# A change to a kernel

A Trainium2 kernel in raw Bass. Each change is traced through the code before it is run; then its result is given, and at the end why.

## The inputs

From the reference program:

~~~python
D_MODEL = 1024
BATCH = 1
SEQ = 256
DEPTH = 2
GRID_W = 64
CTX_LEN = 256
HEAD_DIM = 64
FOURIER_GROUPS = 4
FOURIER_GROUP_CH = 64
FOURIER_W = FOURIER_GROUPS * FOURIER_GROUP_CH
G_HEADS = 8
G_KV = 2
G_GROUP = G_HEADS // G_KV
W_HEADS = 4
W_KV = 2
W_GROUP = W_HEADS // W_KV
WINDOW = 128
Q_BLOCK = 128
N_BRANCH = 3
SPLIT_SIZES = (FOURIER_W,
               G_HEADS * HEAD_DIM, G_KV * HEAD_DIM, G_KV * HEAD_DIM,
               W_HEADS * HEAD_DIM, W_KV * HEAD_DIM, W_KV * HEAD_DIM,
               N_BRANCH * D_MODEL)
IN_W = sum(SPLIT_SIZES)
ROPE_THETA = 10000.0
N_EXPERTS = 16
CAPACITY_FACTOR = 2
EXPERT_FF = D_MODEL
EPS = 1e-6
NEG_INF = -1e30
DEPTH_2 = 1
CHUNK = 64
GLA_HEADS = 4
GLA_DK = 64
GLA_DV = 128
GLA_INNER = GLA_HEADS * GLA_DV
GLA_RANK = 16
GLA_GATE_NORM = 16.0
SSD_HEADS = 8
SSD_P = 64
SSD_N = 64
SSD_GROUPS = 2
SSD_INNER = SSD_HEADS * SSD_P
SSD_CONV_DIM = SSD_INNER + 2 * SSD_GROUPS * SSD_N
CONV_K = 3
D_MIX = GLA_INNER + SSD_INNER
def setup_inputs(seed=0):
    out = dict(first_inputs(seed))
    for name, value in second_inputs(seed + 1).items():
        if name != "x":
            out[name + "_2"] = value
    return out
def setup_inputs(seed=0):
    import zlib
    import numpy as np
    out = dict(_drawn_inputs(seed))
    spreads = {}
    factors = {'b_ada': 3.889,
     'norm1_g': 3.868,
     'q_norm_g': 8.0,
     'k_norm_g': 8.0,
     'sink': 8.0,
     'norm2_g': 2.735,
     'conv_b_2': 5.67,
     'gla_bg_f_2': 4.813,
     'gla_bg_b_2': 4.282,
     'd_skip_2': 4.48}
    for name, (base, spread) in spreads.items():
        noise = np.random.default_rng([zlib.crc32(name.encode()), seed]).standard_normal(out[name].shape)
        drawn = base * np.exp(spread * noise) if base else spread * noise
        out[name] = __import__('jax').numpy.asarray(drawn.astype(out[name].dtype))
    for name, factor in factors.items():
        out[name] = (out[name] * factor).astype(out[name].dtype)
    return out
~~~

## The kernel

This version passes the check below. Parts that the changes do not touch are left out, as marked.

~~~python
from contextlib import ExitStack
import numpy as np
import concourse.bass as bass
from concourse import mybir
F32 = mybir.dt.float32
ACT = mybir.ActivationFunctionType
ALU = mybir.AluOpType
AX = mybir.AxisListType.X
P = 128
D = 1024
KD = D // P
KH = KD // 2
SEQ = 256
TILES = 4
# ... lines 15 to 17 left out
HD = 64
EPS = 1e-6
RING = 4
POOL = 4
# ... lines 22 to 28 left out
CONST = {}
def constants():
    parts, at = [], 0
# ... lines 32 to 42 left out
    norm = 1 / np.sqrt(SEQ * HD)
# ... lines 44 to 54 left out
    inv = np.float32(10000.0) ** (-np.arange(0, 32, 2, dtype=np.float32) / np.float32(32))
# ... lines 56 to 65 left out
        half = 1 << (l - 1)
# ... lines 67 to 87 left out
        before = self.holder.get(r)
# ... lines 89 to 97 left out
def build(nc: bass.Bass, A, out):
    with ExitStack() as ctx:
# ... lines 100 to 108 left out
        S = Sems()
        X = sb("x_tokens", TILES, D)
        ring = sb("weight_ring", RING, SLOT)
        const = sb("const", sum(n for _, n in CONST.values()))
        gate_rows = sb("gate_rows", 4, 512)
# ... lines 114 to 125 left out
        small = sb("small", 176)
        banks = [ctx.enter_context(nc.psum_tensor(f"bank{i}", [P, 512], F32)) for i in range(2 * POOL)]
        pool_banks = {"D": banks[:POOL], "A": banks[POOL:]}
        def bank_of(pool, n):
            return pool_banks[pool][(n - 1) % POOL]
        def C(name, *dims):
            at, n = CONST[name]
# ... lines 133 to 136 left out
        def area(at, *dims):
            n = int(np.prod(dims))
            v = arena[:, at:at + n]
            if len(dims) == 2:
                v = v.rearrange("p (a b) -> p a b", a=dims[0])
            if len(dims) == 3:
                v = v.rearrange("p (a b c) -> p a b c", a=dims[0], b=dims[1])
            return v
        ident = C("ident")
        zero = small[:, 0:1]
        flag, flag_a = small[:, 2:3], small[:, 3:4]
        ones = small[:, 1:2]
        ss, inv, rstd = small[:, 4:8], small[:, 8:12], small[:, 12:16]
# ... lines 150 to 199 left out
        for at, ap in ((0, A["norm_mix_pre_2"][0]), (8, A["norm_ffn_pre_2"][0]), (16, A["c_2"][0]), (24, A["c_ctx_2"]),
                       (32, A["b_mod_2"][0]), (80, A["conv_b_2"][0]), (86, A["gla_bg_f_2"][0]), (88, A["gla_bg_b_2"][0])):
# ... lines 202 to 245 left out
        silu_z = area(7168, 2, 512)
# ... lines 247 to 268 left out
        lev_tmp = area(16896, 512)
# ... lines 270 to 281 left out
        intra = area(15872, 2, 512)
        prod2 = area(13824, 512)
# ... lines 284 to 291 stand in the diff
        ff_silu = area(19968, 2, SEQ)
        rows2 = sb("gla_ssd_gains", 648)
        gla_gain, ssd_gain, skip_gain = rows2[:, 0:128], rows2[:, 128:640], rows2[:, 640:648]
        wg = vec_in.rearrange("p (d h) n -> p d (h n)", d=2)
        dt_bias, neg_a = small[0:16, 100:101], small[0:16, 101:102]
# ... lines 297 to 314 left out
        def pe_block2(pe, T, next_slot, release, turn, turn_streams, turn_half, bank, dense, broadcast_gate):
# ... lines 316 to 326 left out
            def level(keys, queries, cross):
                for par in range(2):
# ... lines 329 to 331 left out
                    for t in range(2):
                        for blk in range(2):
                            at = (2 * t + blk) * P
# ... lines 335 to 385 left out
            own = own_tokens()
# ... lines 387 to 488 left out
            for h in range(8):
# ... lines 490 to 497 left out
                                       XS[:, j, h * HD:h * HD + HD], start=(j == 0), stop=(j == 1))
# ... lines 499 to 520 stand in the diff
                ru = next_slot()
                pe.wait_ge(S(f"slot_landed{ru}"), due(f"slot_landed{ru}", 16))
                for blk in range(min(4, (D_FF - c0) // P)):
                    pe.wait_ge(S("freeD"), due("freeD"))
                    b = bank_of("D", T.n["freeD"])
                    for n, r in enumerate((rg, ru)):
                        for k in range(KD):
                            mm = pe.matmul(b[:, n * SEQ:n * SEQ + SEQ], slot_view(r)[:, k, blk * P:blk * P + P], h3T[:, k, :],
                                           start=(k == 0), stop=(k == KD - 1))
                    mm.then_inc(S("fullD"), 1)
                    if c0 == 0 and blk == 0:
                        ff_first.append(T.n["freeD"])
                release("D", 2)
            pe.wait_ge(S("ffT_ready"), due("ffT_ready", FB))
            for n in range(2):
                pe.wait_ge(S("freeD"), due("freeD"))
                b0 = bank_of("D", T.n["freeD"])
# ... lines 538 to 543 stand in the diff
                    for t in range(2):
# ... lines 545 to 549 left out
                    pieces = 1
# ... lines 551 to 557 stand in the diff
            modulate_stream(4, 0, hT)
            for t in range(2):
                dve.tensor_scalar(X[:, t, :], xg_rows[:, t, :], fin[:, 12 + 2 * t:13 + 2 * t], None, ALU.mult).then_inc(S("x1_ready"), 1)
# ... lines 561 to 564 left out
                dve.tensor_copy(x_raw[:, blk, :], b[:, :]).then_inc(S("freeD"), 1)
# ... lines 566 to 572 left out
                dve.tensor_scalar(xbc[:, blk, :], x_raw[:, blk, :], tap(1, 1), None, ALU.mult).then_inc(S("dve_step"), 1)
# ... lines 574 to 603 left out
            dve.tensor_scalar(dt_raw[0:16, :], b[0:16, :], dt_bias, None, ALU.add).then_inc(S("freeD"), 1)
# ... lines 605 to 609 left out
            dve.tensor_copy(lr_rows[0:32, :], b[0:32, :]).then_inc(S("freeD"), 1)
# ... lines 611 to 617 left out
                dve.tensor_scalar(qc[:, blk, :], b[:, 0:SEQ], SCALE, None, ALU.mult).then_inc(S("freeD"), 1)
# ... lines 619 to 622 left out
                dve.tensor_scalar(gates[:, n, :], b[:, :], vecs[:, 2, 86 + n:87 + n], None, ALU.add).then_inc(S("freeD"), 1)
# ... lines 624 to 630 left out
            dve.tensor_scalar(neg_a, neg_a, -1.0, None, ALU.mult).then_inc(S("dve_step"), 1)
            dve.wait_ge(S("dve_step"), due("dve_step"))
            dve.tensor_scalar(a_rows[0:16, :], dt_rows[0:16, :], neg_a, None, ALU.mult).then_inc(S("dve_step"), 1)
# ... lines 634 to 639 left out
                dve.tensor_tensor_scan(c[:, 1:257], a, a, 0.0, ALU.add, ALU.min).then_inc(S("dve_step"), 1)
                dve.wait_ge(S("dve_step"), due("dve_step"))
            lat, cx = cum_s[0:16, 0:257], cum_s[0:16, 257:514]
            dve.tensor_copy(decays[0:16, 0, :], lat[:, 1:257]).then_inc(S("dve_step"), 1)
            dve.wait_ge(S("dve_step"), due("dve_step"))
            dve.tensor_scalar(decays[0:16, 1, :], lat[:, 0:256], lat[:, 256:257], -1.0, ALU.subtract, ALU.mult).then_inc(S("dve_step"), 1)
            dve.wait_ge(S("dve_step"), due("dve_step"))
            dve.tensor_scalar(decays[0:16, 2, :], cx[:, 1:257], cx[:, 256:257], -1.0, ALU.subtract, ALU.mult).then_inc(S("dve_step"), 1)
            dve.wait_ge(S("dve_step"), due("dve_step"))
            dve.tensor_copy(decays[0:16, 3, :], cx[:, 0:256]).then_inc(S("dve_step"), 1)
# ... lines 650 to 653 left out
            dve.scalar_tensor_tensor(out=gates, in0=gates, scalar=0.0, in1=gate_tmp, op0=ALU.min, op1=ALU.subtract).then_inc(S("dve_step"), 1)
            dve.wait_ge(S("dve_step"), due("dve_step"))
            dve.tensor_scalar(gates, gates, 1.0 / 16.0, None, ALU.mult).then_inc(S("dve_step"), 1)
# ... lines 657 to 662 left out
                    dve.tensor_tensor_scan(cum_g[:, 2 * n + s, 1:257], g, g, 0.0, ALU.add, ALU.min).then_inc(S("dve_step"), 1)
# ... lines 664 to 667 left out
                dve.tensor_copy(QD[:, blk, :], f[:, 0, 1:257]).then_inc(S("dve_step"), 1)
                dve.wait_ge(S("dve_step"), due("dve_step"))
                dve.tensor_scalar(QD[:, 2 + blk, :], g[:, 0, 0:256], g[:, 0, 256:257], -1.0, ALU.subtract, ALU.mult).then_inc(S("dve_step"), 1)
                dve.wait_ge(S("dve_step"), due("dve_step"))
                dve.tensor_scalar(KD_rows[:, blk, :], f[:, 1, 1:257], f[:, 1, 256:257], -1.0, ALU.subtract, ALU.mult).then_inc(S("dve_step"), 1)
                dve.wait_ge(S("dve_step"), due("dve_step"))
                dve.tensor_copy(KD_rows[:, 2 + blk, :], g[:, 1, 0:256]).then_inc(S("dve_step"), 1)
# ... lines 675 to 679 left out
            dve.tensor_copy(V2[:, 2, :], b[:, :]).then_inc(S("freeD"), 1)
# ... lines 681 to 683 left out
                dve.tensor_tensor(decays[0:16, n, :], decays[0:16, n, :], dt_rows[0:16, SEQ:512], ALU.mult).then_inc(S("dve_step"), 1)
# ... lines 685 to 689 left out
                dve.tensor_tensor(QD[:, 2 * d:2 * d + 2, :], QD[:, 2 * d:2 * d + 2, :], qc, ALU.mult).then_inc(S("dve_step"), 1)
                dve.wait_ge(S("dve_step"), due("dve_step"))
                dve.tensor_tensor(KD_rows[:, 2 * d:2 * d + 2, :], KD_rows[:, 2 * d:2 * d + 2, :], kc[:, :, SEQ:512], ALU.mult).then_inc(S("dve_step"), 1)
# ... lines 693 to 695 left out
            def level_args(l):
                half = 1 << (l - 1)
# ... lines 698 to 703 left out
                dve.tensor_tensor(v[:, 0, :, :, 1, :], f1[:, :, :, 1, :], mf, ALU.subtract).then_inc(S("dve_step"), 1)
                dve.wait_ge(S("dve_step"), due("dve_step"))
                dve.tensor_tensor(v[:, 0, :, :, 0, :], mb, b0[:, :, :, 0, :], ALU.subtract).then_inc(S("dve_step"), 1)
                dve.wait_ge(S("dve_step"), due("dve_step"))
                dve.tensor_tensor(v[:, 1, :, :, 0, :], mf, f1[:, :, :, 0, :], ALU.subtract).then_inc(S("dve_step"), 1)
# ... lines 709 to 714 left out
                dve.tensor_tensor(v[:, 0], v[:, 0], qc, ALU.mult).then_inc(S("dve_step"), 1)
# ... lines 716 to 725 left out
                        dve.tensor_copy(att8[:, par, :], b[:, :]).then_inc(S("freeD"), 1)
# ... lines 727 to 732 left out
                        dve.tensor_tensor(dst, src, mask.unsqueeze(1).to_broadcast([P, 4, P]), ALU.mult).then_inc(S("freeD"), 1)
# ... lines 734 to 739 left out
            dve.tensor_copy(cols, b[:, 0:224]).then_inc(S("freeD"), 1)
# ... lines 741 to 765 left out
                dve.tensor_tensor(bc_g[:, 0:4:3, :], tiles_[:, 0:4:3, :], C("after").unsqueeze(1).to_broadcast([P, 2, P]), ALU.mult).then_inc(S("dve_step"), 1)
# ... lines 767 to 770 left out
                dve.tensor_copy(bc_g[:, 1:3, :], tiles_[:, 1:3, :]).then_inc(S("freeD"), 1)
                dve.wait_ge(S("freeD"), due("freeD"))
            for c in range(2):
                for d in range(2):
                    at = 160 + 32 * c + 24 * d
# ... lines 776 to 786 left out
            dve.tensor_copy(SS, b[:, :].rearrange("p (d n) -> p d n", d=2)).then_inc(S("freeD"), 1)
# ... lines 788 to 792 left out
            for t in range(2):
                for g in range(2):
# ... lines 795 to 798 left out
                    for d in range(2):
                        at = t * 80 + (48 if d == 0 else 72) + 4 * g
# ... lines 801 to 804 left out
                    dve.tensor_tensor(y, y, tmp, ALU.add).then_inc(S("dve_step"), 1)
# ... lines 806 to 810 left out
                dve.tensor_tensor(y, y, lev_tmp, ALU.add).then_inc(S("dve_step"), 1)
# ... lines 812 to 818 left out
            sc = small[:, 110:118]
            iv = small[:, 118:126]
            rs = small[:, 126:134]
            def start_norm(n, width):
                dve.tensor_scalar(iv[:, 0:n], sc[:, 0:n], 1.0 / width, EPS, ALU.mult, ALU.add).then_inc(S("dve_step"), 1)
                dve.wait_ge(S("dve_step"), due("dve_step"))
                dve.reciprocal(iv[:, 0:n], iv[:, 0:n]).then_inc(S("inv_ready"), 1)
                dve.wait_ge(S("inv_ready"), due("inv_ready"))
# ... lines 827 to 839 left out
                    dve.scalar_tensor_tensor(out=out_, in0=s[:, at:at + 128], scalar=scalar, in1=by, op0=ALU.mult, op1=ALU.mult).then_inc(S("dve_step"), 1)
# ... lines 841 to 845 left out
            for t in range(2):
# ... lines 847 to 849 left out
                dve.tensor_copy(o, b[:, :]).then_inc(S("freeD"), 1)
                dve.wait_ge(S("freeD"), due("freeD"))
                dve.tensor_tensor(prod2, o, o, ALU.mult).then_inc(S("dve_step"), 1)
                dve.wait_ge(S("dve_step"), due("dve_step"))
                dve.tensor_reduce(sc[:, 4 * t:4 * t + 4], prod2.rearrange("p (h v) -> p h v", h=4), AX, ALU.add).then_inc(S("dve_step"), 1)
                dve.wait_ge(S("dve_step"), due("dve_step"))
            start_norm(8, 128)
            for h in range(8):
# ... lines 858 to 860 left out
                dve.wait_ge(S("rstd_ready"), due("rstd_ready"))
                for t in range(2):
                    o = O[:, t, 0:512]
                    o3 = o.rearrange("p (h v) -> p h v", h=4)
                    dve.tensor_tensor(o3, o3, bc(rs[:, 4 * t:4 * t + 4], P), ALU.mult).then_inc(S("dve_step"), 1)
                    dve.wait_ge(S("dve_step"), due("dve_step"))
                    dve.tensor_tensor(o3, o3, gla_gain.unsqueeze(1).to_broadcast([P, 4, P]), ALU.mult).then_inc(S("dve_step"), 1)
# ... lines 868 to 923 stand in the diff
                dve.tensor_copy(oT2[:, k, :], b[:, 0:SEQ]).then_inc(S("freeD"), 1)
# ... lines 925 to 942 stand in the diff
                dve.wait_ge(S("ff_silu_ready"), due("ff_silu_ready"))
                dve.tensor_tensor(ffT[:, blk, :], b[:, SEQ:512], ff_silu[:, blk % 2, :], ALU.mult).then_inc(S("ffT_ready"), 1)
# ... lines 945 to 953 stand in the diff
            for blk in (1, 3, 5):
# ... lines 955 to 958 left out
                act.activation(flag_a, zero, ACT.Copy).then_inc(S("x_raw_ready_act"), 1)
                act.wait_ge(S("x_raw_ready_act"), due("x_raw_ready_act"))
            def log1p_exp_neg_abs(dst, src):
                act.activation(dst, src, ACT.Abs).then_inc(S("act_step"), 1)
                act.wait_ge(S("act_step"), due("act_step"))
                act.activation(dst, dst, ACT.Exp, scale=-1.0).then_inc(S("act_step"), 1)
                act.wait_ge(S("act_step"), due("act_step"))
                act.activation(dst, dst, ACT.Ln, bias=ones[0:dst.shape[0], :]).then_inc(S("act_step"), 1)
                act.wait_ge(S("act_step"), due("act_step"))
# ... lines 968 to 1041 left out
            def root(n):
                act.wait_ge(S("inv_ready"), due("inv_ready"))
                act.activation(small[:, 126:126 + n], small[:, 118:118 + n], ACT.Sqrt).then_inc(S("rstd_ready"), 1)
                act.wait_ge(S("rstd_ready"), due("rstd_ready"))
            def head_exp(h):
# ... lines 1047 to 1057 left out
                act.activation(s[:, 384:512], b[:, 0:128], ACT.Relu, bias=back_cols[:, h:h + 1]).then_inc(S("act_step"), 1)
                act.wait_ge(S("act_step"), due("act_step"))
# ... lines 1060 to 1066 left out
            root(8)
            for h in range(8):
# ... lines 1069 to 1072 left out
                act.activation(intra[:, :, h * HD:h * HD + HD], b[:, 0:P].rearrange("p (t v) -> p t v", t=2), ACT.Copy).then_inc(S("freeA"), 1)
# ... lines 1074 to 1084 stand in the diff
                act.activation(oT2[:, k, :], b[:, 0:SEQ], ACT.Copy).then_inc(S("freeA"), 1)
# ... lines 1086 to 1096 stand in the diff
                    act.wait_ge(S("ffT_ready"), blk - 1)
# ... lines 1098 to 1108 stand in the diff
            rows2_loads.append((small[at:at + 8, 100:101], A[f"dt_bias_{d}_2"][0].rearrange("(h a) -> h a", a=1)))
            rows2_loads.append((small[at:at + 8, 101:102], A[f"a_log_{d}_2"][0].rearrange("(h a) -> h a", a=1)))
        N_ROWS2 = len(rows2_loads)
        @block.tensor
        def _(pe):
            T = Tally()
            due = T.step
            def release(pool, units=1):
                for _ in range(units):
                    released.append(("full" + pool, T.n["free" + pool]))
            def release_half(mm, units):
                mm.then_inc(S("half_read"), 1)
                T.step("half_read")
                for _ in range(units):
                    released.append(("half_read", T.n["half_read"]))
            slots = Slots()
            def next_slot():
                return slots.take()[0]
            def turn(dst, src):
                return pe.transpose(dst, src, ident[0:src.shape[0], 0:src.shape[0]])
            def mod_step(cur, turned):
                if cur:
# ... lines 1131 to 1137 left out
                    for k in range(KH):
                        for half, r in ((0, r0), (1, r1)):
                            for n in range(2):
                                at = 64 * half + 32 * n
# ... lines 1142 to 1146 left out
                if turned:
# ... lines 1148 to 1150 left out
                    for k in range(KD):
                        for n in range(2):
# ... lines 1153 to 1156 left out
                            elif k // KH == n:
                                at = (k % KH) * P
                                mm = pe.matmul(b[:, 2 * k:2 * k + 2], row_tmp[q, at:at + P], ident[q, pair], start=True, stop=True)
                    mm.then_inc(S("fullD"), 1)
            def turn_streams(src, tiles, strided=False):
                for k in range(KD):
                    pool = "DA"[k % 2]
                    pe.wait_ge(S("free" + pool), due("free" + pool))
                    b = bank_of(pool, T.n["free" + pool])
                    for t in tiles:
                        mm = turn(b[:, t * P:t * P + P], src[:, t, every8(k) if strided else slice(k * P, k * P + P)])
                        if t == tiles[-1]:
                            mm.then_inc(S("full" + pool), 1)
# ... lines 1170 to 1177 left out
            def broadcast_gate(l, g, streams):
                for s in range(streams):
                    for n in range(2):
                        q = 64 * g + 32 * n
                        rows_ = slice(q, q + 2)
                        pe.wait_ge(S("freeD"), due("freeD"))
                        b = bank_of("D", T.n["freeD"])
                        pe.matmul(b[:, :], ident[rows_, q + s:q + s + 1].to_broadcast([2, P]), gate_rows[rows_, l, :],
                                  start=True, stop=True).then_inc(S("fullD"), 1)
            def turn_half(src, s, pool, odd):
                if odd:
                    pe.wait_ge(S("xn_ready"), due("xn_ready", 2))
                for i in range(2):
                    b = bank(pool)
                    for j in range(2):
                        for t in range(2):
                            at, k = (2 * j + t) * P, 4 * i + 2 * j + odd
                            mm = turn(b[:, at:at + P], src[:, 2 * s + t, k * P:k * P + P])
                    mm.then_inc(S("full" + pool), 1)
# ... lines 1197 to 1199 left out
            def mixer(l):
                tiles = range(TILES)
                own = range(TILES) if l == 0 else range(2)
# ... lines 1203 to 1299 left out
            def bank(pool):
                pe.wait_ge(S("free" + pool), due("free" + pool))
                return bank_of(pool, T.n["free" + pool])
# ... lines 1303 to 1307 left out
            def turn_tokens(s):
                pe.wait_ge(S("xn_ready"), due("xn_ready", 2))
                for i in range(4):
                    pool = "DA"[i % 2]
                    b = bank(pool)
                    for j in range(2):
                        for t in range(2):
                            at = (2 * j + t) * P
# ... lines 1316 to 1625 left out
        def _(dve):
            T = Tally()
            due = T.step
            def norm(dst, tiles):
                for t in tiles:
                    dve.tensor_tensor_reduce(dst[:, t, :], X[:, t, :], X[:, t, :], 1.0, 0.0, ALU.mult, ALU.add,
                                             ss[:, t:t + 1]).then_inc(S("dve_step"), 1)
                    dve.wait_ge(S("dve_step"), due("dve_step"))
                n = len(tiles)
                dve.tensor_scalar(inv[:, 0:n], ss[:, 0:n], 1.0 / D, EPS, ALU.mult, ALU.add).then_inc(S("dve_step"), 1)
                dve.wait_ge(S("dve_step"), due("dve_step"))
                dve.reciprocal(inv[:, 0:n], inv[:, 0:n]).then_inc(S("inv_ready"), 1)
                dve.wait_ge(S("inv_ready"), due("inv_ready"))
                dve.wait_ge(S("rstd_ready"), due("rstd_ready"))
                for t in tiles:
                    dve.tensor_scalar(dst[:, t, :], X[:, t, :], rstd[:, t:t + 1], None, ALU.mult).then_inc(S("xn_ready"), 1)
                    dve.wait_ge(S("xn_ready"), due("xn_ready"))
# ... lines 1643 to 1674 left out
            def modulate(dst, which, streams):
                for k in range(0, KD, 2):
                    dve.wait_ge(S("fullD"), due("fullD"))
                    b = bank_of("D", T.n["fullD"])
                    for s in range(streams):
                        signal = "freeD" if s == streams - 1 else "dve_step"
                        dve.tensor_scalar(dst[:, k, s * SEQ:s * SEQ + SEQ], b[:, s * SEQ:s * SEQ + SEQ],
                                          mod_cols[:, which, 0, k, s:s + 1], mod_cols[:, which, 1, k, s:s + 1],
                                          ALU.mult, ALU.add).then_inc(S(signal), 1)
                        dve.wait_ge(S(signal), due(signal))
                    dve.memset(flag, 0.0).then_inc(S("hT_ready_dve"), 1)
                    dve.wait_ge(S("hT_ready_dve"), due("hT_ready_dve"))
# ... lines 1687 to 1895 left out
            def modulate_stream(which, s, dst):
                for i in range(2):
                    dve.wait_ge(S("fullD"), due("fullD"))
                    b = bank_of("D", T.n["fullD"])
                    for j in range(2):
                        k = 4 * i + 2 * j
                        signal = "freeD" if j else "dve_step"
                        dve.tensor_scalar(dst[:, k, s * SEQ:s * SEQ + SEQ], b[:, j * SEQ:j * SEQ + SEQ], mod_cols[:, which, 0, k, s:s + 1],
                                          mod_cols[:, which, 1, k, s:s + 1], ALU.mult, ALU.add).then_inc(S(signal), 1)
                        dve.wait_ge(S(signal), due(signal))
                    dve.memset(flag, 0.0).then_inc(S("hT_ready_dve"), 1)
                    dve.wait_ge(S("hT_ready_dve"), due("hT_ready_dve"))
# ... lines 1908 to 1997 left out
            def experts(l):
                ns = 2 if l == 0 else 1
                nt = 2 * ns
                last = ns - 1
# ... lines 2002 to 2076 left out
                for e in range(E):
# ... lines 2078 to 2089 left out
                    rows_ = slice(CAP * (e % 4), CAP * (e % 4) + CAP)
                    for n in range(2):
                        for s in range(ns):
                            last = n == 1 and s == ns - 1
                            signal = "freeD" if last else "dve_step"
# ... lines 2095 to 2098 left out
                    dve.memset(flag, 0.0).then_inc(S("out_ready"), 1)
# ... lines 2100 to 2103 left out
                    if l and e == 4:
                        start_tile(2)
# ... lines 2106 to 2111 stand in the diff
                    take_last_scatter()
            dve.memset(small[:, :], 0.0).then_inc(S("dve_step"), 1)
# ... lines 2114 to 2116 left out
            for _ in range(POOL):
                dve.memset(flag, 0.0).then_inc(S("freeD"), 1)
                dve.wait_ge(S("freeD"), due("freeD"))
            dve.memset(gate_rows[:, :, :], 0.0).then_inc(S("gate_rows_clear"), 1)
# ... lines 2121 to 2144 left out
            dve.memset(flag, 0.0).then_inc(S("vecs_ready"), 1)
# ... lines 2146 to 2148 left out
            dve.memset(flag, 0.0).then_inc(S("mod_cols_ready"), 1)
            dve.wait_ge(S("mod_cols_ready"), due("mod_cols_ready"))
# ... lines 2151 to 2157 stand in the diff
            due = T.step
            def norm(n):
                act.wait_ge(S("inv_ready"), due("inv_ready"))
                act.activation(rstd[:, 0:n], inv[:, 0:n], ACT.Sqrt).then_inc(S("rstd_ready"), 1)
                act.wait_ge(S("rstd_ready"), due("rstd_ready"))
            def heads_norm():
                act.wait_ge(S("inv_ready"), due("inv_ready"))
                act.activation(head_rstd, head_inv, ACT.Sqrt).then_inc(S("rstd_ready"), 1)
                act.wait_ge(S("rstd_ready"), due("rstd_ready"))
            def modulate(dst, which, streams):
                for k in range(1, KD, 2):
                    act.wait_ge(S("fullA"), due("fullA"))
                    b = bank_of("A", T.n["fullA"])
                    for s in range(streams):
                        signal = "freeA" if s == streams - 1 else "act_step"
                        act.activation(dst[:, k, s * SEQ:s * SEQ + SEQ], b[:, s * SEQ:s * SEQ + SEQ], ACT.Identity,
                                       scale=mod_cols[:, which, 0, k, s:s + 1], bias=mod_cols[:, which, 1, k, s:s + 1]).then_inc(S(signal), 1)
                        act.wait_ge(S(signal), due(signal))
                    act.activation(flag_a, zero, ACT.Copy).then_inc(S("hT_ready_act"), 1)
                    act.wait_ge(S("hT_ready_act"), due("hT_ready_act"))
# ... lines 2178 to 2220 left out
            def mixer(l):
                own = range(TILES) if l == 0 else range(2)
# ... lines 2223 to 2291 left out
            def modulate_stream(which, s, dst, odd=1):
                for i in range(2):
                    act.wait_ge(S("fullA"), due("fullA"))
                    b = bank_of("A", T.n["fullA"])
                    for j in range(2):
                        k = 4 * i + 2 * j + odd
                        signal = "freeA" if j else "act_step"
                        act.activation(dst[:, k, s * SEQ:s * SEQ + SEQ], b[:, j * SEQ:j * SEQ + SEQ], ACT.Identity,
                                       scale=mod_cols[:, which, 0, k, s:s + 1], bias=mod_cols[:, which, 1, k, s:s + 1]).then_inc(S(signal), 1)
                        act.wait_ge(S(signal), due(signal))
                    act.activation(flag_a, zero, ACT.Copy).then_inc(S("hT_ready_act"), 1)
                    act.wait_ge(S("hT_ready_act"), due("hT_ready_act"))
            def square(dst, src, total):
                act.activation(dst, src, ACT.Square, accum_out=total).then_inc(S("squares_ready"), 1)
                act.wait_ge(S("squares_ready"), due("squares_ready"))
            def square_tile(t):
                square(xn[:, t, :], X[:, t, :], ss[:, t:t + 1])
            def load_block2_rows():
                act.wait_ge(S("wg_clear"), 1)
# ... lines 2311 to 2316 stand in the diff
                    act.dma_start(dst, src).then_inc(S("block2_rows_landed"), 16)
            def root_tile(t):
                act.wait_ge(S("inv_ready"), due("inv_ready"))
                act.activation(rstd[:, t:t + 1], inv[:, t:t + 1], ACT.Sqrt).then_inc(S("rstd_ready"), 1)
                act.wait_ge(S("rstd_ready"), due("rstd_ready"))
            def modulate_tokens(l, s):
                for i in (1, 3):
                    act.wait_ge(S("fullA"), due("fullA"))
                    b = bank_of("A", T.n["fullA"])
                    for j in range(2):
                        k = 4 * (i // 2) + 1 + 2 * j
                        signal = "freeA" if j else "act_step"
# ... lines 2329 to 2331 left out
                    act.activation(flag_a, zero, ACT.Copy).then_inc(S("hT_ready_act"), 1)
# ... lines 2333 to 2344 left out
            def experts(l):
                ns = 2 if l == 0 else 1
                last = ns - 1
# ... lines 2348 to 2377 left out
                for e in range(E):
                    for n in range(2):
                        job = gate_up_jobs[l, e] + n
# ... lines 2381 to 2441 left out
            root_tile(0)
            root_tile(1)
# ... lines 2444 to 2446 left out
            root_tile(2)
            root_tile(3)
# ... lines 2449 to 2452 left out
                act.dma_start(dst, src).then_inc(S("smalls_landed_0"), 16)
# ... lines 2454 to 2460 stand in the diff
        "gla_bg_b_2 gla_norm_2 a_log_f_2 a_log_b_2 dt_bias_f_2 dt_bias_b_2 d_skip_2 ssd_norm_2 w_out_2 w_gate_2 "
# ... lines 2462 to 2475 left out
~~~

## The check

Each version is built for the chip and then run in the instruction-level simulator with its race detector on. The run must end, and the outputs must be finite and agree with the reference within bounds. A version can fail by a data race, a semaphore race, a deadlock, NaN or inf, wrong values, a read of memory that it has not written, or a refusal by the build. The simulator fills memory that was never written with NaN and refuses most reads of bytes that still belong to an earlier tile. The race detector takes semaphore waits and drains, with what follows from them, as order. Queue order serves between TensorE's matmuls and transposes, except in the row-tile case below; on another engine it does not order a compute instruction's write after an earlier compute instruction's read, whatever the distance. It also counts as data races, when nothing orders them, two engines on one PSUM bank and 32-partition quadrant, reads included; two matmuls from different row tiles of one tiling mode into one bank and quadrant; and two Pool instructions in which different Q7 cores both read or both write the same 16 partitions, the cores being counted from each operand's start partition. A wait on an engine's compute instruction covers its earlier compute instructions. Most reads of SBUF or PSUM bytes last written under another tensor's name are refused, padding included.

## Change 1, to the kernel above

~~~diff
--- before.py
+++ after.py
@@ -284,8 +284,8 @@
         O = X[:, 2:4, :]
         oT2 = area(0, KD, SEQ)
         Y = area(4096, 2, D)
-        gain_b = area(9216, D)
-        gate3_b = area(8192, 1, D)
+        gate3_b = area(8192, 2, D)
+        y_junk = area(22528, 512)
         xn3 = area(10240, 2, D)
         h3T = area(12288, KD, SEQ)
         ffT = area(14336, FB, SEQ)
@@ -499,22 +499,29 @@
                 mm.then_inc(S("fullA"), 1)
                 if h in (1, 2):
                     next(own)
-            broadcast_gate(2, 0, 1)
+            pe.wait_ge(S("post_rows_ready"), 1)
+            for g in range(2):
+                for n in range(2):
+                    q = 64 * g + 32 * n
+                    b = bank("A")
+                    pe.matmul(b[:, :], ident[q:q + 2, q:q + 1].to_broadcast([2, P]), gate_rows[q:q + 2, 2, :],
+                              start=True, stop=True).then_inc(S("fullA"), 1)
             pe.wait_ge(S("o_ready"), due("o_ready"))
             turn_streams(O, range(2))
             pe.wait_ge(S("oT2_ready_dve"), due("oT2_ready_dve", 4))
             pe.wait_ge(S("oT2_ready_act"), due("oT2_ready_act", 4))
-            for n in range(2):
-                r = next_slot()
+            halves = [next_slot(), next_slot()]
+            for r in halves:
                 pe.wait_ge(S(f"slot_landed{r}"), due(f"slot_landed{r}", 16))
-                for t in range(2):
+            for t in range(2):
+                for r in halves:
                     dense("D", t, r, oT2)
-                release("D")
-            broadcast_gate(2, 1, 1)
-            pe.wait_ge(S("xn_ready"), due("xn_ready", 2))
-            turn_streams(xn3, range(2))
-            pe.wait_ge(S("hT_ready_dve"), due("hT_ready_dve", 4))
-            pe.wait_ge(S("hT_ready_act"), due("hT_ready_act", 4))
+                    y_jobs.append(T.n["freeD"])
+            release("D", 2)
+            turn_half(xn3, 0, "A", 1)
+            turn_half(xn3, 0, "D", 0)
+            pe.wait_ge(S("hT_ready_dve"), due("hT_ready_dve", 2))
+            pe.wait_ge(S("hT_ready_act"), due("hT_ready_act", 2))
             for c0 in range(0, D_FF, 512):
                 rg = next_slot()
                 pe.wait_ge(S(f"slot_landed{rg}"), due(f"slot_landed{rg}", 16))
@@ -538,6 +545,7 @@
                 pe.wait_ge(S("freeD"), due("freeD"))
                 b1 = bank_of("D", T.n["freeD"])
                 bs = (b0, b1)
+                y_jobs.extend((T.n["freeD"] - 1, T.n["freeD"]))
                 for k0 in range(0, FB, KD):
                     r = next_slot()
                     pe.wait_ge(S(f"slot_landed{r}"), due(f"slot_landed{r}", 16))
@@ -551,7 +559,8 @@
                     if k0 + KD >= FB:
                         release("D", 3)
         ff_first = []
-        def dve_block2(dve, T, norm, modulate, modulate_stream):
+        y_jobs = []
+        def dve_block2(dve, T, modulate_stream):
             due = T.step
             def bc(v, n):
                 return v.unsqueeze(2).to_broadcast([P, v.shape[1], n])
@@ -868,56 +877,24 @@
                     dve.wait_ge(S("dve_step"), due("dve_step"))
                     dve.tensor_tensor(o, o, silu_r[:, t, :], ALU.mult).then_inc(S("dve_step"), 1)
                     dve.wait_ge(S("dve_step"), due("dve_step"))
-            dve.wait_ge(S("intra_ready"), due("intra_ready"))
-            for t in range(2):
-                y = O[:, t, 512:1024]
-                dve.tensor_tensor(y, y, intra[:, t, :], ALU.add).then_inc(S("dve_step"), 1)
-                dve.wait_ge(S("dve_step"), due("dve_step"))
-                dve.tensor_tensor(y, y, silu_z[:, t, :], ALU.mult).then_inc(S("dve_step"), 1)
-                dve.wait_ge(S("dve_step"), due("dve_step"))
-                dve.tensor_tensor(lev_tmp, y, y, ALU.mult).then_inc(S("dve_step"), 1)
-                dve.wait_ge(S("dve_step"), due("dve_step"))
-                dve.tensor_reduce(sc[:, 2 * t:2 * t + 2], lev_tmp.rearrange("p (g v) -> p g v", g=2), AX, ALU.add).then_inc(S("dve_step"), 1)
-                dve.wait_ge(S("dve_step"), due("dve_step"))
+            for g in range(2):
+                at = slice(512 + 256 * g, 768 + 256 * g)
+                y, own = O[:, :, at], slice(256 * g, 256 * g + 256)
+                dve.wait_ge(S("intra_ready"), due("intra_ready"))
+                dve.tensor_tensor(y, y, intra[:, :, own], ALU.add).then_inc(S("dve_step"), 1)
+                dve.wait_ge(S("dve_step"), due("dve_step"))
+                dve.tensor_tensor(y, y, silu_z[:, :, own], ALU.mult).then_inc(S("y_gated"), 1)
+                dve.wait_ge(S("y_gated"), due("y_gated"))
+            dve.wait_ge(S("squares_ready"), due("squares_ready", 4))
             start_norm(4, 256)
             dve.wait_ge(S("rstd_ready"), due("rstd_ready"))
             for t in range(2):
-                y = O[:, t, 512:1024]
-                y2 = y.rearrange("p (g v) -> p g v", g=2)
-                dve.tensor_tensor(y2, y2, bc(rs[:, 2 * t:2 * t + 2], 256), ALU.mult).then_inc(S("dve_step"), 1)
-                dve.wait_ge(S("dve_step"), due("dve_step"))
-                dve.tensor_tensor(y, y, ssd_gain, ALU.mult).then_inc(S("dve_step"), 1)
-                dve.wait_ge(S("dve_step"), due("dve_step"))
-            def gate_and_gain(which):
-                for n in range(2):
-                    dve.wait_ge(S("fullD"), due("fullD"))
-                    b = bank_of("D", T.n["fullD"])
-                    dve.tensor_copy(gate3_b[:, 0, n * 512:n * 512 + 512], b[:, :]).then_inc(S("freeD"), 1)
-                    dve.wait_ge(S("freeD"), due("freeD"))
-                if which == 0:
-                    dve.memset(flag, 0.0).then_inc(S("mixer2_done"), 1)
-                    dve.wait_ge(S("mixer2_done"), due("mixer2_done"))
-                dve.wait_ge(S("gain_landed"), due("gain_landed", 16))
-                dve.tensor_tensor(gate3_b[:, 0, :], gate3_b[:, 0, :], gain_b, ALU.mult).then_inc(S("dve_step"), 1)
-                dve.wait_ge(S("dve_step"), due("dve_step"))
-                dve.memset(flag, 0.0).then_inc(S("gain_used"), 1)
-                dve.wait_ge(S("gain_used"), due("gain_used"))
-            def post(last):
-                for t in range(2):
-                    dve.tensor_tensor_reduce(xn3[:, t, :], Y[:, t, :], Y[:, t, :], 1.0, 0.0, ALU.mult, ALU.add, sc[:, t:t + 1]).then_inc(S("dve_step"), 1)
-                    dve.wait_ge(S("dve_step"), due("dve_step"))
-                start_norm(2, D)
-                dve.wait_ge(S("rstd_ready"), due("rstd_ready"))
-                for t in range(2):
-                    dve.scalar_tensor_tensor(out=Y[:, t, :], in0=Y[:, t, :], scalar=rs[:, t:t + 1], in1=gate3_b[:, 0, :],
-                                             op0=ALU.mult, op1=ALU.mult).then_inc(S("dve_step"), 1)
-                    dve.wait_ge(S("dve_step"), due("dve_step"))
-                    signal = "out_ready_rows" if last else "dve_step"
-                    dve.tensor_tensor(X[:, t, :], X[:, t, :], Y[:, t, :], ALU.add).then_inc(S(signal), 1)
+                for g in range(2):
+                    y = O[:, t, 512 + 256 * g:768 + 256 * g]
+                    signal = "o_ready" if t and g else "dve_step"
+                    dve.scalar_tensor_tensor(out=y, in0=y, scalar=rs[:, 2 * t + g:2 * t + g + 1], in1=ssd_gain[:, 256 * g:256 * g + 256],
+                                             op0=ALU.mult, op1=ALU.mult).then_inc(S(signal), 1)
                     dve.wait_ge(S(signal), due(signal))
-            gate_and_gain(0)
-            dve.memset(flag, 0.0).then_inc(S("o_ready"), 1)
-            dve.wait_ge(S("o_ready"), due("o_ready"))
             for k in range(0, KD, 2):
                 dve.wait_ge(S("fullD"), due("fullD"))
                 b = bank_of("D", T.n["fullD"])
@@ -925,18 +902,41 @@
                 dve.wait_ge(S("freeD"), due("freeD"))
                 dve.memset(flag, 0.0).then_inc(S("oT2_ready_dve"), 1)
                 dve.wait_ge(S("oT2_ready_dve"), due("oT2_ready_dve"))
-            def take_y():
+            def take_y(t, n, g):
+                dve.wait_ge(S("fullD"), due("fullD"))
+                b = bank_of("D", T.n["fullD"])
+                dve.wait_ge(S("squares_ready"), due("squares_ready"))
+                c = sc[:, 2 * t + n:2 * t + n + 1]
+                dve.tensor_scalar(iv[:, t:t + 1], c, 1.0 / D, iv[:, t:t + 1] if n else EPS, ALU.mult, ALU.add).then_inc(S("dve_step"), 1)
+                dve.wait_ge(S("dve_step"), due("dve_step"))
+                if n:
+                    dve.reciprocal(iv[:, t:t + 1], iv[:, t:t + 1]).then_inc(S("inv_ready"), 1)
+                    dve.wait_ge(S("inv_ready"), due("inv_ready"))
+                dve.tensor_tensor(Y[:, t, n * 512:n * 512 + 512], b[:, :], gate3_b[:, g, n * 512:n * 512 + 512], ALU.mult).then_inc(S("freeD"), 1)
+                dve.wait_ge(S("freeD"), due("freeD"))
+            def add_y(t, signal):
+                dve.wait_ge(S("rstd_ready"), due("rstd_ready"))
                 for n in range(2):
-                    for t in range(2):
-                        dve.wait_ge(S("fullD"), due("fullD"))
-                        b = bank_of("D", T.n["fullD"])
-                        dve.tensor_copy(Y[:, t, n * 512:n * 512 + 512], b[:, :]).then_inc(S("freeD"), 1)
-                        dve.wait_ge(S("freeD"), due("freeD"))
-            take_y()
-            post(False)
-            gate_and_gain(1)
-            norm(xn3, range(2))
-            modulate(h3T, 5, 1)
+                    half = slice(n * 512, n * 512 + 512)
+                    dve.scalar_tensor_tensor(out=X[:, t, half], in0=Y[:, t, half], scalar=rs[:, t:t + 1], in1=X[:, t, half],
+                                             op0=ALU.mult, op1=ALU.add).then_inc(S(signal), 1)
+                    dve.wait_ge(S(signal), due(signal))
+            dve.wait_ge(S("gate3_ready"), due("gate3_ready"))
+            for t in range(2):
+                take_y(t, 0, 0)
+                take_y(t, 1, 0)
+                add_y(t, "x2_ready")
+                for n in range(2):
+                    dve.wait_ge(S("squares_ready"), due("squares_ready"))
+                    dve.tensor_scalar(inv[:, t:t + 1], ss[:, 2 * t + n:2 * t + n + 1], 1.0 / D, inv[:, t:t + 1] if n else EPS,
+                                      ALU.mult, ALU.add).then_inc(S("dve_step"), 1)
+                    dve.wait_ge(S("dve_step"), due("dve_step"))
+                dve.reciprocal(inv[:, t:t + 1], inv[:, t:t + 1]).then_inc(S("inv_ready"), 1)
+                dve.wait_ge(S("inv_ready"), due("inv_ready"))
+                dve.wait_ge(S("rstd_ready"), due("rstd_ready"))
+                dve.tensor_scalar(xn3[:, t, :], X[:, t, :], rstd[:, t:t + 1], None, ALU.mult).then_inc(S("xn_ready"), 1)
+                dve.wait_ge(S("xn_ready"), due("xn_ready"))
+            modulate_stream(5, 0, h3T)
             for blk in range(FB):
                 dve.wait_ge(S("fullD"), due("fullD"))
                 b = bank_of("D", T.n["fullD"])
@@ -945,9 +945,13 @@
                 dve.wait_ge(S("ffT_ready"), due("ffT_ready"))
                 dve.memset(flag, 0.0).then_inc(S("freeD"), 1)
                 dve.wait_ge(S("freeD"), due("freeD"))
-            take_y()
-            post(True)
-        def act_block2(act, T, norm, modulate, modulate_stream):
+            take_y(0, 0, 1)
+            take_y(1, 0, 1)
+            take_y(0, 1, 1)
+            take_y(1, 1, 1)
+            add_y(0, "out_ready_rows")
+            add_y(1, "out_ready_rows")
+        def act_block2(act, T, square, root_tile, modulate_stream):
             due = T.step
             modulate_stream(4, 0, hT)
             act.wait_ge(S("x1_ready"), due("x1_ready", 2))
@@ -1074,11 +1078,24 @@
                 act.wait_ge(S("freeA"), due("freeA"))
                 if h in (1, 2):
                     take_own(silu_z[:, h - 1, :], ACT.Silu)
-            act.activation(flag_a, zero, ACT.Copy).then_inc(S("intra_ready"), 1)
-            act.wait_ge(S("intra_ready"), due("intra_ready"))
+                if h % 4 == 3:
+                    act.activation(flag_a, zero, ACT.Copy).then_inc(S("intra_ready"), 1)
+                    act.wait_ge(S("intra_ready"), due("intra_ready"))
+            act.activation(flag_a, zero, ACT.Sqrt).then_inc(S("act_step"), 1)
+            act.wait_ge(S("act_step"), due("act_step"))
+            for g in range(2):
+                act.wait_ge(S("y_gated"), due("y_gated"))
+                for t in range(2):
+                    square(y_junk[:, 0:256], O[:, t, 512 + 256 * g:768 + 256 * g], small[:, 110 + 2 * t + g:111 + 2 * t + g])
             root(4)
-            act.wait_ge(S("mixer2_done"), due("mixer2_done"))
-            act.dma_start(gain_b, A["norm_mix_post_2"][0].partition_broadcast(P)).then_inc(S("gain_landed"), 16)
+            for g in range(2):
+                for n in range(2):
+                    act.wait_ge(S("fullA"), due("fullA"))
+                    b = bank_of("A", T.n["fullA"])
+                    act.activation(gate3_b[:, g, n * 512:n * 512 + 512], b[:, :], ACT.Copy).then_inc(S("freeA"), 1)
+                    act.wait_ge(S("freeA"), due("freeA"))
+            act.activation(flag_a, zero, ACT.Copy).then_inc(S("gate3_ready"), 1)
+            act.wait_ge(S("gate3_ready"), due("gate3_ready"))
             for k in range(1, KD, 2):
                 act.wait_ge(S("fullA"), due("fullA"))
                 b = bank_of("A", T.n["fullA"])
@@ -1086,11 +1103,22 @@
                 act.wait_ge(S("freeA"), due("freeA"))
                 act.activation(flag_a, zero, ACT.Copy).then_inc(S("oT2_ready_act"), 1)
                 act.wait_ge(S("oT2_ready_act"), due("oT2_ready_act"))
-            root(2)
-            act.wait_ge(S("gain_used"), due("gain_used"))
-            act.dma_start(gain_b, A["norm_ffn_post_2"][0].partition_broadcast(P)).then_inc(S("gain_landed"), 16)
-            norm(2)
-            modulate(h3T, 5, 1)
+            def square_y(job, t, n):
+                act.wait_ge(S("fullD"), job)
+                square(y_junk, pool_banks["D"][(job - 1) % POOL][:, :], small[:, 110 + 2 * t + n:111 + 2 * t + n])
+            def root_y(t):
+                act.wait_ge(S("inv_ready"), due("inv_ready"))
+                act.activation(small[:, 126 + t:127 + t], small[:, 118 + t:119 + t], ACT.Sqrt).then_inc(S("rstd_ready"), 1)
+                act.wait_ge(S("rstd_ready"), due("rstd_ready"))
+            for t in range(2):
+                for n in range(2):
+                    square_y(y_jobs[2 * t + n], t, n)
+                root_y(t)
+                for n in range(2):
+                    act.wait_ge(S("x2_ready"), due("x2_ready"))
+                    square(y_junk, X[:, t, n * 512:n * 512 + 512], ss[:, 2 * t + n:2 * t + n + 1])
+                root_tile(t)
+            modulate_stream(5, 0, h3T)
             for blk in range(FB):
                 job = ff_first[0] + blk
                 if blk > 1:
@@ -1098,11 +1126,18 @@
                 act.wait_ge(S("fullD"), job)
                 act.activation(ff_silu[:, blk % 2, :], pool_banks["D"][(job - 1) % POOL][:, 0:SEQ], ACT.Silu).then_inc(S("ff_silu_ready"), 1)
                 act.wait_ge(S("ff_silu_ready"), due("ff_silu_ready"))
-            root(2)
+            act.activation(flag_a, zero, ACT.Sqrt).then_inc(S("act_step"), 1)
+            act.wait_ge(S("act_step"), due("act_step"))
+            for n in range(2):
+                for t in range(2):
+                    square_y(y_jobs[4 + 2 * n + t], t, n)
+                    if n:
+                        root_y(t)
             for t in range(2):
-                act.wait_ge(S("out_ready_rows"), t + 1)
-                act.dma_start(out[0, t * P:t * P + P, :], X[:, t, :]).then_inc(S("out_stored"), 16)
-            act.wait_ge(S("out_stored"), 32)
+                for n in range(2):
+                    act.wait_ge(S("out_ready_rows"), 2 * t + n + 1)
+                    act.dma_start(out[0, t * P:t * P + P, n * 512:n * 512 + 512], X[:, t, n * 512:n * 512 + 512]).then_inc(S("out_stored"), 16)
+            act.wait_ge(S("out_stored"), 64)
         rows2_loads = [(gla_gain, A["gla_norm_2"][0].partition_broadcast(P)), (ssd_gain, A["ssd_norm_2"][0].partition_broadcast(P)),
                        (skip_gain, A["d_skip_2"][0].partition_broadcast(P))]
         for at, d in ((0, "f"), (8, "b")):
@@ -2106,6 +2141,9 @@
                         start_tile(3)
                         finish_tile(2, X)
                         finish_tile(3, X)
+                        dve.wait_ge(S("post_gains_landed"), 4 * 16)
+                        dve.tensor_tensor(gate_rows[0:98, 2, :], gate_rows[0:98, 2, :], gate_rows[0:98, 1, :], ALU.mult).then_inc(S("post_rows_ready"), 1)
+                        dve.wait_ge(S("post_rows_ready"), due("post_rows_ready"))
                 if l == 0:
                     take_scatter(True)
                 else:
@@ -2151,7 +2189,7 @@
             for l in range(DEPTH):
                 mixer(l)
                 experts(l)
-            dve_block2(dve, T, norm, modulate, modulate_stream)
+            dve_block2(dve, T, modulate_stream)
         @block.scalar
         def _(act):
             T = Tally()
@@ -2311,6 +2349,10 @@
                 for n in range(2):
                     q = 32 * n
                     act.dma_start(gate_rows[q:q + 2, 0, :], A["final_g"][512 * n:512 * n + 512].partition_broadcast(2)).then_inc(S("final_gain_landed"), 16)
+                for g, name in ((0, "norm_mix_post_2"), (1, "norm_ffn_post_2")):
+                    for n in range(2):
+                        q = 64 * g + 32 * n
+                        act.dma_start(gate_rows[q:q + 2, 1, :], A[name][0, 512 * n:512 * n + 512].partition_broadcast(2)).then_inc(S("post_gains_landed"), 16)
                 act.dma_start(wg[0:16, 0, :], A["gla_wg_f_2"][0]).then_inc(S("wg_landed"), 16)
                 act.dma_start(wg[16:32, 1, :], A["gla_wg_b_2"][0]).then_inc(S("wg_landed"), 16)
                 for dst, src in rows2_loads:
@@ -2454,7 +2496,7 @@
             for l in range(DEPTH):
                 mixer(l)
                 experts(l)
-            act_block2(act, T, norm, modulate, modulate_stream)
+            act_block2(act, T, square, root_tile, modulate_stream)
 _INS = ("x c ctx c_ctx w_ada b_ada norm1_g w_in q_norm_g k_norm_g sink w_br_fourier w_br_global w_br_window w_out "
         "norm2_g w_router w_gate_e w_up_e w_down_e final_g c_2 ctx_2 c_ctx_2 w_mod_2 b_mod_2 norm_mix_pre_2 "
         "norm_mix_post_2 norm_ffn_pre_2 norm_ffn_post_2 w_in_2 conv_w_2 conv_b_2 gla_wg_f_2 gla_bg_f_2 gla_wg_b_2 "
~~~

### Trace

1. Inventory, in diff order.
- `gain_b` goes. `gate3_b` grows to arena columns 8192..10240, and `y_junk` is new at 22528..23040.
- PE: waits `post_rows_ready`, sends four broadcasts into A banks, takes both halves' slots up front with t outside r, fills `y_jobs`, and uses `turn_half` with two-count hT waits.
- PE, feed-forward: `y_jobs.extend`.
- DVE: the SSD part runs by group (`y_gated`, four `squares_ready`), then new `take_y`, `add_y`, `x2_ready` and `modulate_stream`.
- ACT: two `intra_ready`, squares into `y_junk`, the `gate3_b` copies, `square_y`, `root_y`, and output in halves.
- DVE experts: `gate_rows` level 2 times level 1 over 98 partitions. ACT: four DMAs into level 1.
- Signatures change at the two calls.

2. Arena overlaps.
- `silu_z` is 7168..8192, `gate3_b` 8192..10240, `xn3` 10240..12288, `h3T` 12288..14336. They abut without overlap.
- `ff_silu` ends at 20480, below `y_junk`. The arena's length and any older tenant of 22528 are in left-out lines.
- Could ACT's `gate3_b` write meet an older reader? ACT first passes `root(4)`, whose `inv_ready` wait covers all DVE work up to `start_norm(4)`. Its `fullA` wait covers earlier PE work. Later DVE lines read O, `rs` and `ssd_gain`, none in that range.

3. SSD groups.
- ACT signals `intra_ready` at h=3 and h=7. `silu_z` is filled at h=1 and h=2, so the first signal covers it, and heads 0..3 are columns 0..256.
- DVE g=0 takes O columns 512..768 and signals `y_gated` 1. ACT squares t=0 and t=1 into small 110 and 112. g=1 gives 111 and 113.
- Does DVE overwrite y under ACT's read? Its next write to y follows `due("squares_ready", 4)`.
- `start_norm(4,256)` reads columns 2t+g, and `rs[:, 2*t+g]` uses the same order. `sc` was last read by `start_norm(8)`, before `y_gated`.
- `o_ready` comes once, at t=1, g=1. PE's single wait covers the earlier DVE writes.

4. Broadcasts and A banks.
- PE sends (g,n) = (0,0),(0,1),(1,0),(1,1), each after its own `freeA`, into four successive A banks. Row tiles 0, 32, 64, 96 therefore never share a live bank.
- ACT drains them in that order, then the four odd transposes. PE's A order is the same: eight heads (with own jobs), four broadcasts, four turns.
- Can this lock? ACT stands at `y_gated`, which needs `intra_ready`, already sent. DVE needs nothing from the broadcasts before `o_ready`. No cycle appears.
- DVE reads `gate3_b` after `gate3_ready`.

5. Projection jobs and the shared PSUM read.
- PE appends `T.n["freeD"]` after each dense: (t0,n0),(t0,n1),(t1,n0),(t1,n1), so `y_jobs[2*t+n]` fits. The tensor block is traced before the scalar block, so the list is full when ACT indexes it.
- ACT waits `fullD >= job` and squares the bank. DVE waits `fullD`, then `squares_ready`, and only then reads the bank and signals `freeD`. The Trainium skill's PSUM page makes even two reads of one bank and quadrant a collision; the `squares_ready` wait separates these. ACT's next square is on another bank, and PE's rewrite waits on `freeD`.
- Slots: two are held together out of a ring of four and released once both are read. The next pair takes the other two.

6. Counts in the t loop.
- ACT for t=0: two squares, `root_y(0)`, two X squares, `root_tile(0)`. DVE: `take_y` twice (two squares, one `inv_ready`), `add_y` (one rstd, two `x2_ready`), two squares, one `inv_ready`, one rstd, `xn_ready`. They agree; t=1 repeats.
- Small columns: `iv[t]` is rewritten after DVE has waited for ACT's root, and `sc` 110..113 are rewritten after `root(4)` has waited on `inv_ready`. `rs[t]` is rewritten only after an `inv_ready` later than its last DVE read. Each `y_junk` write is waited for inside `square`.
- The tensor_scalar mixes an immediate with one fp32 [P,1] pointer, as the Vector page allows.
- `xn_ready` is raised twice, and `turn_half` waits for 2 at its odd call.

7. Transposes to h3T.
- i=0 on A holds k=1 and k=3, i=1 holds 5 and 7. ACT's k=4i+2j+1 matches. D holds 0,2 then 4,6 for DVE.
- Each engine raises its hT semaphore twice, as PE now expects.

8. Feed-forward end.
- PE appends (b0,b1) for n=0, then n=1. ACT's `4+2*n+t` and DVE's order (0,0),(1,0),(0,1),(1,1) fit. `inv_ready` comes at (0,1) and (1,1), where ACT calls `root_y`.
- DVE can reach take (1,1) while ACT is in `root_y(0)`, which waits only on an earlier signal.
- Output: `out_ready_rows` 1..4 matches 2t+n+1, and 4×16=64.
- Algebra: the squares are taken on raw y, and gate times gain multiplies Y before `rs`. The result equals the old formula.

9. `gate_rows`, the remaining place.
- All four levels are zeroed at the start, so rows 2..31 and the like count as written over 0:98 and are not the NaN fill. Both DVE inputs start at partition 0. The 64 wait covers four DMAs, and PE waits for the product.
- Do the level 1 DMAs overwrite layer 1's gates before their last broadcast? `load_block2_rows` waits on `wg_clear`; its call, that increment and layer 1's last broadcast are left out. The same gap covers whether `wg_clear` can depend on DVE passing e=4. The printed lines show neither a late reader nor a cycle.
- Writers of level 2 appear to finish in `mixer(1)`, ahead of `experts(1)`; the exact lines are not printed.

10. Weighing. No printed line gives a race, a lock or a wrong index. The riskiest new access is ACT and DVE both reading a D bank, closed by `dve.wait_ge(S("squares_ready"), due("squares_ready"))` in `take_y`. What remains open is level 1's reuse, a possible data race or wrong gate, and the hidden tenancy of `y_junk`. The forecast is that the version should pass.

Verdict before the run: it passes the check (chance of passing: 76 in 100).

### Result

The version passed the check.

## Why change 1 passed

A near version failed with a data race:

~~~text
PsumBankConflict: PSUM bank conflict (core 0): Activation READ(bank1) and the earlier DVE READ(bank1) both use PSUM bank 1, partitions 0-31, and nothing orders them: the earlier instruction is DVE instruction #1545 and engine Activation is only synchronized with DVE instructions through #1544.
Prior Instruction I-10235 : DVE TensorTensor wait:S[fullD]>=454 out=[dt.float32@arena_set+4096:[[23552, 128], [1, 512]]] in=[dt.float32@bank1_set:[[512, 128], [1, 512]], dt.float32@arena_set+8192:[[23552, 128], [1, 512]]] op=AluOpType.mult  update:S[dve_step]++1
[cut]
~~~

From that version to this one:

~~~diff
--- before.py
+++ after.py
@@ -906,13 +906,13 @@
                 dve.wait_ge(S("fullD"), due("fullD"))
                 b = bank_of("D", T.n["fullD"])
-                dve.tensor_tensor(Y[:, t, n * 512:n * 512 + 512], b[:, :], gate3_b[:, g, n * 512:n * 512 + 512], ALU.mult).then_inc(S("dve_step"), 1)
-                dve.wait_ge(S("dve_step"), due("dve_step"))
                 dve.wait_ge(S("squares_ready"), due("squares_ready"))
                 c = sc[:, 2 * t + n:2 * t + n + 1]
-                dve.tensor_scalar(iv[:, t:t + 1], c, 1.0 / D, iv[:, t:t + 1] if n else EPS, ALU.mult, ALU.add).then_inc(S("freeD"), 1)
-                dve.wait_ge(S("freeD"), due("freeD"))
+                dve.tensor_scalar(iv[:, t:t + 1], c, 1.0 / D, iv[:, t:t + 1] if n else EPS, ALU.mult, ALU.add).then_inc(S("dve_step"), 1)
+                dve.wait_ge(S("dve_step"), due("dve_step"))
                 if n:
                     dve.reciprocal(iv[:, t:t + 1], iv[:, t:t + 1]).then_inc(S("inv_ready"), 1)
                     dve.wait_ge(S("inv_ready"), due("inv_ready"))
+                dve.tensor_tensor(Y[:, t, n * 512:n * 512 + 512], b[:, :], gate3_b[:, g, n * 512:n * 512 + 512], ALU.mult).then_inc(S("freeD"), 1)
+                dve.wait_ge(S("freeD"), due("freeD"))
             def add_y(t, signal):
                 dve.wait_ge(S("rstd_ready"), due("rstd_ready"))
~~~

It holds because in `take_y` the multiply that reads the PSUM bank now comes last. `square_y` on ACT and `tensor_tensor` on DVE both read the same D bank, and both may start once `fullD` reaches the job's count; that count orders neither against the other. The line that orders them is `dve.wait_ge(S("squares_ready"), due("squares_ready"))`, met before `b[:, :]` is read. `freeD` is then raised by that read, so PE cannot refill early.

The near version has the `tensor_tensor` ahead of that wait. Its message names the pair: DVE I-10235, `wait:S[fullD]>=454`, writing arena 4096 from bank1 and arena 8192, against an Activation READ of bank1. (454-1)%4 is 1, output 4096 is `Y` at t=0, n=0, and 8192 is the first half of `gate3_b`: the first `take_y(0, 0, 0)`. Activation was synchronised with DVE only through #1544, and the DVE read was #1545.

The rule comes from the message and from the PSUM page: two engines on one bank and quadrant conflict, reads against reads included. The page measured ScalarE-read with VectorE-read raising the error on trn2.

The trace in hindsight. The forecast was right. Step 5 decided it: it named the shared read, cited the read-against-read rule and closed it with the `squares_ready` wait, which is what the near version lacks at that point. The arena sums, the semaphore counts per t, the 4×16 waits and the job order recount correctly. Step 2 left the arena's length open; the message's row of 23552 holds `y_junk`, which ends at 23040. Steps 2 and 9 rested on left-out lines for older tenants of 22528, for `wg_clear` and for the reuse of level 1; the pass settles these for the simulator only.

To carry over. When a change lets a second engine read a PSUM bank and 32-partition quadrant that another engine also reads, check that a semaphore wait, or what follows from one, stands between the two reads themselves; both waiting on the producer's full count does not order them.
